# A change to a kernel

A Trainium2 kernel in raw Bass. Each change is traced through the code before it is run; then its result is given, and at the end why.

## The inputs

From the reference program:

~~~python
D_MODEL = 2048
BATCH = 1
SEQ = 256
DEPTH = 1
DA_HEADS = 4
DA_HD = 64
DA_W = DA_HEADS * 2 * DA_HD
SW_HEADS = 8
SW_KV = 2
SW_HD = 64
WINDOW = 128
SW_QW = SW_HEADS * SW_HD
SW_KW = SW_KV * SW_HD
MB_HEADS = 8
MB_HD = 64
MB_W = MB_HEADS * MB_HD
MB_BLOCK = 256
MB_TOPK = 3
MB_CHUNK = 32
Q_BLOCK = 128
N_BUCKETS = 32
MAX_DIST = 128
N_ATT_HEADS = DA_HEADS + SW_HEADS + MB_HEADS
N_BRANCH = 3
IN_W = 3 * DA_W + SW_QW + 2 * SW_KW + 3 * MB_W + N_BRANCH * D_MODEL
D_FF = 5632
CONV_W = 3
EPS = 1e-6
DEPTH_2 = 2
SB_HEADS = 8
SB_HEAD_DIM = 128
SB_WIDTH = SB_HEADS * SB_HEAD_DIM
POOL_WINDOWS = (2, 4, 8, 16)
POOL_GROUPS = len(POOL_WINDOWS)
POOL_WIDTH = D_MODEL - SB_WIDTH
POOL_GROUP_DIM = POOL_WIDTH // POOL_GROUPS
MIX_WIDTH = SB_WIDTH + POOL_WIDTH
EVEN_IN = 4 * SB_WIDTH + 2 * POOL_WIDTH
BLOCK_Q = 128
RWKV_HEAD_DIM = 64
RWKV_HEADS = D_MODEL // RWKV_HEAD_DIM
DECAY_LORA = 96
ICLR_LORA = 96
GN_EPS = 64e-5
L2_EPS = 1e-12
LN_EPS = 1e-5
N_EVEN = (DEPTH_2 + 1) // 2
def setup_inputs(seed=0):
    out = dict(first_inputs(seed))
    for name, value in second_inputs(seed + 1).items():
        if name != "x":
            out[name + "_2"] = value
    return out
def setup_inputs(seed=0):
    import zlib
    import numpy as np
    out = dict(_drawn_inputs(seed))
    spreads = {}
    factors = {'diff_subln_g': 3.129,
     'sinks': 5.254,
     'post_mix_g': 2.949,
     'pre_ffn_g': 3.091,
     'post_ffn_g': 4.315,
     'conv_b': 2.994,
     'od_w1_2': 8.0,
     'od_w2_2': 8.0,
     'od_a0_2': 7.562,
     'od_k_k_2': 23.03,
     'od_k_a_2': 4.981,
     'od_gn_w_2': 6.75,
     'od_gn_b_2': 25.304}
    for name, (base, spread) in spreads.items():
        noise = np.random.default_rng([zlib.crc32(name.encode()), seed]).standard_normal(out[name].shape)
        drawn = base * np.exp(spread * noise) if base else spread * noise
        out[name] = __import__('jax').numpy.asarray(drawn.astype(out[name].dtype))
    for name, factor in factors.items():
        out[name] = (out[name] * factor).astype(out[name].dtype)
    return out
~~~

## The kernel

This version passes the check below. Parts that the changes do not touch are left out, as marked.

~~~python
import math
from contextlib import ExitStack
import numpy as np
import concourse.bass as bass
from concourse import mybir
F32 = mybir.dt.float32
F32R = mybir.dt.float32r
ALU = mybir.AluOpType
ACT = mybir.ActivationFunctionType
AX = mybir.AxisListType
D = 2048
KT = D // 128
# ... lines 13 to 15 left out
PANEL = 512
EPS = 1e-6
# ... lines 18 to 77 left out
    at, out = 0, {}
# ... lines 79 to 92 left out
def build(nc, a, segments="ABCD"):
# ... lines 94 to 97 left out
    PH = 87
    def at(name, shape, dt, kb):
        return nc.alloc_sbuf_tensor_at(name, shape, dt, offset=BASE + int(kb * KB))
    semaphores = {}
    def sem(name):
        if name not in semaphores:
            semaphores[name] = ctx.enter_context(nc.semaphore(name))
        return semaphores[name]
# ... lines 106 to 113 left out
    AHEAD = 3
    X = at("X", [128, 2, D], F32, 64)
    ident = at("ident", [128, 128], F32, 80)
    gains = at("gains", [128, 128], F32, 80.5)
    conv = at("conv", [128, 4, 88], F32, 81)
    stat = at("stat", [128, 128], F32, 82.5)
    nstat = at("nstat", [128, 96], F32, 83)
    small = at("small", [128, 128], F32, 83.5)
    vec_in = at("vec_in", [128, 128], F32, 84)
    conv_in = at("conv_in", [88, 4, 128], F32, 84.5)
    PS = [ctx.enter_context(nc.psum_tensor(f"bank{i}", [128, 512], F32)) for i in range(8)]
    jobs = []
    plan = {}
# ... lines 127 to 132 left out
        plan[name] = j
# ... lines 134 to 136 left out
        for j in jobs:
            if g < j.g0 + j.panels * j.chunks:
                return j, (g - j.g0) // j.chunks, (g - j.g0) % j.chunks
        return None, 0, 0
# ... lines 141 to 146 stand in the diff
                w, k0, col, width = j.weights(p)
                if wait:
                    sp.wait_ge(sem("w_low_made"), g * 2 - 6)
                sp.dma_start(raw[slot][:, :, 0:width],
                             w[:, k0 + 4 * c:k0 + 4 * c + 4, bass.ds(col, width)]
                             ).then_inc(sem(f"raw_loaded{slot}"), 16)
            if not j.looped:
                for p in range(j.panels):
                    for c in range(j.chunks):
                        if j.name == "odd_out" and p == 0 and c == 2:
# ... lines 157 to 162 stand in the diff
                if j.g0 == 0:
                    for p in range(j.looped):
                        for c in range(j.chunks):
                            g = p * j.chunks + c
# ... lines 167 to 174 left out
    def split_high(act, u, n, width, first_uses):
        raw_half = raw[n // 2 % 4][:, 2 * (n % 2):2 * (n % 2) + 2, 0:width]
        if n % 2 == 0:
            act.wait_ge(sem(f"raw_loaded{n // 2 % 4}"), first_uses)
        if not (isinstance(u, int) and u < 4):
            act.wait_ge(sem("w_used"), u - 3)
        act.activation(wh[n % 4][:, :, 0:width], raw_half, ACT.Copy).then_inc(sem("w_high_made"), 1)
    def split_low(vec, u, n, width):
        raw_half = raw[n // 2 % 4][:, 2 * (n % 2):2 * (n % 2) + 2, 0:width]
        vec.wait_ge(sem("w_high_made"), u + 1)
        vec.tensor_tensor(wl[n % 4][:, :, 0:width], raw_half, wh[n % 4][:, :, 0:width].bitcast(F32), ALU.subtract
                          ).then_inc(sem("w_low_made"), 1)
    def split_units(eng, high, j, first, count, i=None):
        for m in range(first + AHEAD, first + AHEAD + count):
            n = 2 * j.g0 + m
            if i is None:
                w = width_of(n // 2)
                if not w or n == 2 * plan["odd_out"].g0 + AHEAD:
                    continue
                if high:
                    split_high(eng, n, n, w, 16 * (n // 8 + 1))
                else:
                    split_low(eng, n, n, w)
            else:
                per = j.looped * j.chunks
                last = j.g0 + (j.panels // j.looped - 1) * per + m // 2
                if not width_of(last):
                    raise ValueError("a looped job cannot end the stream")
                if high:
                    split_high(eng, i * (2 * per) + n, n, PANEL, i * (4 * per) + 16 * (n // 8 + 1))
                else:
                    split_low(eng, i * (2 * per) + n, n, PANEL)
    def splits(eng, high, j, g_rel, count, i=None):
        split_units(eng, high, j, 2 * g_rel, 2 * count, i)
    def split_early(eng, high):
        n = 2 * plan["odd_out"].g0 + AHEAD
        if high:
# ... lines 212 to 223 stand in the diff
        acc = [PS[2 * par + t] for t in range(2)]
        pe.wait_ge(sem("acc_free"), P + 1)
        for c in range(j.chunks):
            hi, lo, k0 = j.stationary(p_static, c)
            for half in range(2):
                n = (2 * (j.g0 + (p_static if isinstance(p_static, int) else p_static[1]) * j.chunks + c) + half) % 4
                pe.wait_ge(sem("w_low_made"), g * 2 + (2 * c + half + 1))
                for k in (2 * half, 2 * half + 1):
                    if ready is not None:
                        ready(c, k)
                    for t in range(2):
                        xh = hi[:, k0 + k, 128 * t:128 * t + 128]
                        xl = lo[:, k0 + k, 128 * t:128 * t + 128]
                        b = acc[t][:, 0:width]
                        pe.matmul(b, xh, wh[n][:, k % 2, 0:width], start=(c == 0 and k == 0), stop=False)
                        pe.matmul(b, xh, wl[n][:, k % 2, 0:width], start=False, stop=False)
                        mm = pe.matmul(b, xl, wh[n][:, k % 2, 0:width], start=False,
                                       stop=(c == j.chunks - 1 and k == 3))
# ... lines 242 to 255 stand in the diff
                r = ready_first if p == 0 else None
                panel_products(pe, j, p, j.g0 + p * j.chunks, j.p0 + p, r,
                               None if each is None else (lambda p: lambda c: each(p * j.chunks + c))(p))
                if between:
                    between(p)
            return
        if ready_first is not None:
            ready_first(None, None)
        with pe.Fori(0, j.panels // j.looped) as i:
# ... lines 265 to 279 stand in the diff
        per = j.looped * j.chunks
        with act.Fori(0, j.panels // j.looped) as i:
# ... lines 282 to 295 stand in the diff
                    post(p)
            return
        with vec.Fori(0, j.panels // j.looped) as i:
            for q in range(j.looped):
                splits(vec, False, j, q * j.chunks, j.chunks, i)
                if post:
                    post((i, q))
# ... lines 303 to 306 left out
    class Turn:
        count = high = 0
        def __init__(self, tiles, split):
            self.tiles, self.split = tiles, split
            self.first, self.first_high = Turn.count, Turn.high
# ... lines 312 to 319 stand in the diff
                pe.wait_ge(sem("turned_read"), m - 3)
            for k in range(2):
                for t in range(2):
# ... lines 323 to 330 stand in the diff
            if scale is None or scale(2 * n) is None:
                act.activation(out[:, 2 * n:2 * n + 2, :], bank[:, :], ACT.Copy
                               ).then_inc(sem("x_high_made"), 1)
            else:
# ... lines 335 to 342 stand in the diff
            if scale is None or scale(2 * n) is None:
                vec.tensor_tensor(lo[:, 2 * n:2 * n + 2, :],
                                  bank[:, :].rearrange("p (k s) -> p k s", k=2),
                                  hi[:, 2 * n:2 * n + 2, :].bitcast(F32), ALU.subtract
                                  ).then_inc(sem("turned_read"), 1)
            else:
                for k in range(2):
                    op = vec.scalar_tensor_tensor(
                        out=lo[:, 2 * n + k, :], in0=bank[:, 256 * k:256 * k + 256],
                        scalar=scale(2 * n + k), in1=hi[:, 2 * n + k, :].bitcast(F32),
                        op0=ALU.mult, op1=ALU.subtract)
                op.then_inc(sem("turned_read"), 1)
    def turned_ready(pe, turn):
        def ready(c, k):
            if c is None:
# ... lines 358 to 363 stand in the diff
        def __init__(self, col, width, n, eps):
            self.at = slice(col, col + width)
            self.n, self.eps = n, eps
            self.first = Root.count
            Root.count += 1
    Root.count = 0
    def root_vec_1(vec, r):
        vec.tensor_scalar(stat[:, r.at], stat[:, r.at], 1.0 / r.n, r.eps, ALU.mult, ALU.add
                          ).then_inc(sem("mean_made"), 1)
    def root_act(act, r):
        act.wait_ge(sem("mean_made"), r.first + 1)
        act.activation(stat[:, r.at], stat[:, r.at], ACT.Sqrt).then_inc(sem("root_made"), 1)
    def root_vec_2(vec, r):
        vec.wait_ge(sem("root_made"), r.first + 1)
        vec.reciprocal(stat[:, r.at], stat[:, r.at]).then_inc(sem("inverse_made"), 1)
        vec.wait_ge(sem("inverse_made"), r.first + 1)
    def square_sums(act, src, cols, junk, ready):
        ready()
        for t in range(2):
            op = act.activation(junk[:, t, :] if junk.shape[1] == 2 else junk[:, 0, :], src(t), ACT.Square,
                                accum_out=stat[:, cols + t:cols + t + 1])
            if t == 0 and junk.shape[1] == 1:
                op.then_inc(sem("square_half"), 1)
                SQ.act += 1
                act.wait_ge(sem("square_half"), SQ.act)
        op.then_inc(sem("squares_made"), 1)
    class SQ:
# ... lines 391 to 421 stand in the diff
    FT = at("a_feature_rows", [128, 22, S], F32, PH + 32)
    KS = at("a_k_swapped", [128, 2, 128], F32, PH + 54)
    FB = [at(f"a_bias{i}", [128, 384], F32, PH + 86 + 1.5 * i) for i in range(4)]
    PR = [at(f"a_probs{i}", [128, 384], F32, PH + 92 + 1.5 * i) for i in range(2)]
    PT = [at(f"a_probs_turned{i}", [128, 384], F32, PH + 95 + 1.5 * i) for i in range(2)]
    TM = at("a_first_map", [128, 2, 128], F32, PH + 98)
    flip = at("a_flip", [128, 128], F32, PH + 99)
    tab = at("a_table", [34, 20], F32, PH + 99.5)
    buckets = at("a_buckets", [34, 384], F32, PH + 100)
    rev = at("a_bias_rows", [20, 384], F32, PH + 101.5)
# ... lines 432 to 438 stand in the diff
    GA = at("a_gates", [128, 2, 3 * D], F32, PH + 56)
    BR = [at(f"a_branch{i}", [128, 2, PANEL], F32, PH + 104 + 4 * i) for i in range(2)]
    BG = [at(f"a_gate_bias{i}", [128, PANEL], F32, PH + 112 + 2 * i) for i in range(2)]
    MX = at("a_mix", [128, 2, D], F32, PH)
# ... lines 443 to 449 left out
    if "A" in segments:
# ... lines 451 to 461 left out
        TA_h, TA_f, TA_y, TA_m = Turn(16, True), Turn(22, False), Turn(12, True), Turn(16, True)
        RT_x, RT_sub, RT_mix = Root(0, 2, D, EPS), Root(2, 8, 128, EPS), Root(10, 2, D, EPS)
# ... lines 464 to 469 left out
        out += [("c", 12 + h, 14 + h // 2, h % 2, 18 + h // 2, V_COL["c"] + 64 * h, 64, 1536 + 64 * h)
                for h in range(8)]
        return out
    U = units()
# ... lines 474 to 479 stand in the diff
        gp.dma_start(buckets[:, :], table("buckets")[0:34, :]).then_inc(sem("a_loaded"), 16)
        for i, n in enumerate(("lam_q1", "lam_k1", "lam_q2", "lam_k2")):
            gp.dma_start(lamv[:, i, :], a[n][0].partition_broadcast(128)).then_inc(sem("a_loaded"), 16)
        gp.dma_start(sinks[:, :], a["sinks"][0].partition_broadcast(128)).then_inc(sem("a_loaded"), 16)
        gp.dma_start(subg[:, :], a["diff_subln_g"].rearrange("o p -> p o")).then_inc(sem("a_loaded"), 16)
        gp.wait_ge(sem("bias_rows_made"), 1)
        gp.dma_start(bias_rows, rev[:, :]).then_inc(sem("bias_rows_stored"), 16)
        gp.wait_ge(sem("bias_rows_stored"), 16)
        for h in range(20):
            if h >= 4:
                gp.wait_ge(sem("scores"), last_use[h - 4] + 1)
            for q, (c, w) in enumerate(((0, 128), (128, 256))):
                src = bass.AP(tensor=bias_rows.tensor, offset=384 * h + 128 * (1 - q), ap=[[1, 128], [1, w]])
                gp.dma_start(FB[h % 4][:, c:c + w], src).then_inc(sem(f"bias_loaded{h % 4}"), 16)
# ... lines 494 to 502 left out
    def ft_source(k, t):
        if k == 13:
            return KS[:, t, :]
# ... lines 506 to 519 stand in the diff
        for i in range(len(U) + 2):
            if i < len(U):
                kind, h, qt, half, kt, vc, w, oc = U[i]
                r = slice(64 * half, 64 * half + 64)
                bank = PS[4 + i % 2]
                if i == 0:
                    pe.wait_ge(sem("turned_read"), TA_f.first + 11)
# ... lines 527 to 534 left out
            if 1 <= i <= len(U):
# ... lines 536 to 539 left out
                for b in range(3):
                    tr = pe.transpose(PS[6 + n % 2][:, 128 * b:128 * b + 128], PR[n % 2][:, 128 * b:128 * b + 128],
                                      ident[:, :])
                tr.then_inc(sem("probs_transposed"), 1)
# ... lines 544 to 557 left out
        turn_pe(pe, TA_y, lambda k, t: PJ[:, t, (128 * k if k < 8 else 512 + 128 * k):(128 * k if k < 8 else 512 + 128 * k) + 128],
                y_ready)
        run_pe(pe, plan["gates"])
        run_pe(pe, plan["branches"], lambda c, k: pe.wait_ge(sem("turned_read"), TA_y.first + 6) if k == 0 else None)
        turn_pe(pe, TA_m, lambda k, t: MX[:, t, 128 * k:128 * k + 128],
# ... lines 563 to 575 stand in the diff
                act.wait_ge(sem("max_made"), MAXES[i])
                if i >= 2:
                    act.wait_ge(sem("probs_transposed"), i - 1)
                if kind == "b":
                    s = h - 4
                    act.activation(small[:, 48 + 2 * s:50 + 2 * s], nstat[:, 2 * i:2 * i + 2], ACT.Exp,
# ... lines 582 to 587 left out
            if i >= 1:
# ... lines 589 to 592 left out
                act.activation(PT[n % 2][:, :], PS[6 + n % 2][:, 0:384], ACT.Copy).then_inc(sem("probs_turned"), 1)
        for h in range(4):
            for t in range(2):
                act.wait_ge(sem("y_made"), 8)
                n = 2 * h + t
                op = act.activation(JK[:, 0, 128 * n:128 * n + 128], PJ[:, t, 128 * h:128 * h + 128], ACT.Square,
                                    accum_out=stat[:, 2 + 4 * t + h:3 + 4 * t + h])
# ... lines 600 to 606 stand in the diff
            col = b * D + n * PANEL
            act.wait_ge(sem("gate_biased"), 12)
            act.activation(GA[:, :, col:col + PANEL], GA[:, :, col:col + PANEL], ACT.Sigmoid)
            if p >= 2:
                act.wait_ge(sem("mix_made"), p - 1)
        run_act(act, jb, lambda p, t: BR[p % 2][:, t, :], free=gate)
        turn_high(act, TA_m, mh)
        run_act(act, plan["mix_out"], lambda p, t: YA[:, t, PANEL * p:PANEL * p + PANEL])
        square_sums(act, lambda t: YA[:, t, :], 10, JK,
                    lambda: act.wait_ge(sem("acc_free"), plan["mix_out"].p0 + 4 + 2))
        root_act(act, RT_mix)
    MAXES = []
    n_max = 0
    for u in U:
# ... lines 621 to 646 stand in the diff
        vec.tensor_copy(KS[:, :, 64:128], PJ[:, :, 2048:2112]).then_inc(sem("k_swapped"), 1)
        for n in range(11):
            vec.wait_ge(sem("turned"), TA_f.first + n + 1)
            q = n in (0, 1, 4, 5, 7, 8)
            m = TA_f.first + n
            vec.tensor_scalar(FT[:, 2 * n:2 * n + 2, :], PS[4 + m % 4][:, :].rearrange("p (k s) -> p k s", k=2),
                              0.125 if q else 1.0, None, ALU.mult).then_inc(sem("turned_read"), 1)
        nv = 2
        for i in range(len(U) + 2):
            if i < len(U):
# ... lines 657 to 662 left out
                if kind == "b":
                    vec.wait_ge(sem("max_made"), MAXES[i] - 1)
                    vec.tensor_scalar(nstat[:, 2 * i:2 * i + 2], nstat[:, 2 * i:2 * i + 2],
                                      small[:, 40 + h - 4:41 + h - 4], None, ALU.min).then_inc(sem("max_made"), 1)
            if i >= 2:
# ... lines 668 to 671 left out
                if kind == "b":
                    s = h - 4
                    vec.tensor_tensor(sm, sm, small[:, 48 + 2 * s:50 + 2 * s], ALU.add).then_inc(sem("a_vec"), 1)
                    nv += 1
                    vec.wait_ge(sem("a_vec"), nv)
                vec.reciprocal(sm, sm).then_inc(sem("a_vec"), 1)
                nv += 1
                vec.wait_ge(sem("a_vec"), nv)
                bank = PS[n % 2]
                if kind == "a" and half == 1:
                    vec.tensor_scalar(sm, sm, small[:, 37:38], None, ALU.mult).then_inc(sem("a_vec"), 1)
                    nv += 1
                    vec.wait_ge(sem("a_vec"), nv)
                for t in range(2):
                    src, r = bank[:, 128 * t:128 * t + w], small[:, 64 + 2 * n + t:65 + 2 * n + t]
# ... lines 687 to 695 left out
        vec.wait_ge(sem("squares_made"), 2)
# ... lines 697 to 703 left out
        def bias(p):
            P = panel_number(jg, p)
            vec.wait_ge(sem("acc_free"), P + 3)
# ... lines 707 to 713 left out
        def mix(p):
            n, b = p // 3, p % 3
            vec.wait_ge(sem("acc_free"), jb.p0 + p + 3)
# ... lines 717 to 720 left out
            else:
# ... lines 722 to 724 left out
                vec.tensor_tensor(m, m, BR[p % 2][:, :, :], ALU.add).then_inc(sem("mix_made"), 1)
# ... lines 726 to 728 left out
        vec.wait_ge(sem("squares_made"), 3)
# ... lines 730 to 733 left out
    def add_normed(vec, y, col, row, done):
# ... lines 735 to 737 left out
        for t in range(2):
            vec.wait_ge(sem(done), t + 1)
            vec.tensor_tensor(X[:, t, :], X[:, t, :], y[:, t, :], ALU.add).then_inc(sem(done), 1)
# ... lines 741 to 751 left out
    CW = at("b_taps", [128, 2, 4, 4], F32, 86.5)
# ... lines 753 to 764 left out
    def b_pool(gp):
        gp.wait_ge(sem("mix_added"), 4) if "A" in segments else gp.wait_ge(sem("x_loaded"), 16)
        gp.dma_start(XKEPT, X[:, :, :]).then_inc(sem("x_kept"), 16)
        gp.wait_ge(sem("ff_low_made"), ROUNDS)
        gp.wait_ge(sem("x_kept"), 16)
        gp.dma_start(X[:, :, :], XKEPT).then_inc(sem("x_back"), 16)
        gp.dma_start(RB[:, :], a["post_ffn_g"][0].partition_broadcast(128)).then_inc(sem("ffn_gain_loaded"), 16)
    def b_pe(pe):
        turn_pe(pe, TB_h, lambda k, t: BN[:, t, 128 * k:128 * k + 128], lambda n: pe.wait_ge(sem("b_normed"), 1))
        j = plan["up"]
        turned_ready(pe, TB_h)(None, None)
        def turn_up(i, q, first=False):
            pe.wait_ge(sem("acc_free"), i * 2 + (j.p0 + q + 3))
            for b in range(2):
# ... lines 779 to 781 left out
                for k in range(2):
                    for t in range(2):
                        f = 2 * b + k
                        tr = pe.transpose(bank[:, 256 * k + 128 * t:256 * k + 128 * t + 128],
                                          UP[q][:, t, 128 * f:128 * f + 128], ident[:, :])
                tr.then_inc(sem("up_turned"), 1)
# ... lines 788 to 802 left out
        run_pe(pe, plan["down"], lambda c, k: pe.wait_ge(sem("ff_low_made"), c + 1) if k == 0 else None)
    def b_act(act):
        square_sums(act, lambda t: X[:, t, :], 12, JB,
                    lambda: act.wait_ge(sem("mix_added"), 4) if "A" in segments else act.wait_ge(sem("x_loaded"), 16))
# ... lines 807 to 815 left out
        def last_tap(i, q):
            act.wait_ge(sem("taps_ready"), i * 2 + (q + 1))
            for b in range(2):
                act.wait_ge(sem("up_turned"), i * 4 + (2 * q + b + 1))
                for k in range(2):
                    f = 2 * b + k
                    op = act.activation(CV[q][:, f, :], PS[4 + 2 * q + b][:, 256 * k:256 * k + 256], ACT.Identity,
                                        scale=CW[:, q, 2, f:f + 1], bias=CW[:, q, 3, f:f + 1])
# ... lines 824 to 827 left out
        def high(i):
            act.wait_ge(sem("ff_made"), i + 1)
            act.activation(fh[:, bass.ds(i * 4, 4), :], CV[1][:, :, :], ACT.Copy).then_inc(sem("ff_high_made"), 1)
# ... lines 831 to 859 left out
        square_sums(act, lambda t: YB[:, t, :], 14, JB2, lambda: act.wait_ge(sem("acc_free"), jd.p0 + 4 + 2))
        root_act(act, RT_f)
    JB2 = at("b_squares_out", [128, 1, D], F32, PH + 24)
    def b_vec(vec):
        vec.wait_ge(sem("squares_made"), SQB)
# ... lines 865 to 871 left out
        def panel(i, q, first=0, count=4):
            at = q * 4 + first
            splits(vec, False, j, at, count, i) if not isinstance(i, int) else splits(vec, False, j, i * 8 + at, count)
        def taps(i, q, free):
            if free:
                vec.wait_ge(sem("last_tap"), i * 4 + (2 * q - 2))
            src = conv[:, :, bass.ds(i * 4 + 44 * q, 4)]
            vec.tensor_copy(CW[:, q, :, :], src).then_inc(sem("taps_ready"), 1)
            vec.wait_ge(sem("taps_ready"), i * 2 + (q + 1))
        def older_taps(i, q, between=None):
            for b in range(2):
# ... lines 883 to 885 left out
                for k in range(2):
                    f = 2 * b + k
                    for lag in (1, 2):
                        src = PS[4 + 2 * q + b][:, 256 * k:256 * k + 256 - lag]
# ... lines 890 to 900 left out
        def low(i):
            vec.wait_ge(sem("ff_high_made"), i + 1)
            vec.tensor_tensor(fl[:, bass.ds(i * 4, 4), :], CV[1][:, :, :], fh[:, bass.ds(i * 4, 4), :].bitcast(F32),
                              ALU.subtract).then_inc(sem("ff_low_made"), 1)
        def gate(i, free, between=None):
            taps(i, 0, free)
            older_taps(i, 0, between)
        def value(i, free, between=None):
# ... lines 909 to 931 left out
        vec.wait_ge(sem("squares_made"), SQB + 1)
# ... lines 933 to 942 left out
    SP = [at(f"c_softplus{i}", [128, 384], F32, PH + 96 + 1.5 * i) for i in range(2)]
# ... lines 944 to 949 left out
    before = at("c_before", [128, 128], F32, PH + 116)
# ... lines 951 to 965 left out
    def c_ready(e):
        if "B" in segments:
            e.wait_ge(sem("ffn_added"), 4)
        else:
            e.wait_ge(sem("x_loaded"), 16)
# ... lines 971 to 978 left out
        gp.dma_start(before[:, :], table("before")).then_inc(sem("c_loaded"), 16)
# ... lines 980 to 991 left out
    def c_pe(pe):
        turn_pe(pe, TC_x, lambda k, t: X[:, t, 128 * k:128 * k + 128], lambda n: c_ready(pe))
        run_pe(pe, plan["even_qkv"], turned_ready(pe, TC_x))
        def rows(n):
            if n == 0:
                pe.wait_ge(sem("acc_free"), plan["even_qkv"].p0 + 6 + 2)
            m = TC_f.first + n
            pe.wait_ge(sem("turned_read"), m - 3)
            for k in (2 * n, 2 * n + 1):
                for t in range(2):
                    tr = pe.transpose(PS[4 + m % 4][:, 256 * (k % 2) + 128 * t:256 * (k % 2) + 128 * t + 128],
                                      PC[:, t, 128 * k:128 * k + 128], ident[:, :])
            tr.then_inc(sem("turned"), 1)
        def scores(h):
            if h == 0:
                pe.wait_ge(sem("turned_read"), TC_f.first + 8)
# ... lines 1008 to 1014 left out
        def logs(n):
            bank, sp = PS[4 + n % 2], SP[n % 2]
# ... lines 1017 to 1032 left out
        def pool_sums(g):
            bank = PS[7]
            if g == 0:
                pe.wait_ge(sem("acc_free"), plan["even_rest"].p0 + 4 + 2)
# ... lines 1037 to 1054 left out
        def each(c):
            if c < STICK_AT:
                rows(2 * c)
                rows(2 * c + 1)
            for step, first in ((scores, STICK_AT), (logs, STICK_AT + 2), (values, STICK_AT + 4)):
                if head_at(c, first) is not None:
                    step(head_at(c, first))
            if c >= POOL_AT:
                g, odd = divmod(c - POOL_AT, 2)
                (pool_products if odd else pool_sums)(g)
# ... lines 1065 to 1069 left out
    def c_act(act):
# ... lines 1071 to 1087 left out
        def each(c):
            if c % 4 == 0 and c // 4 in (1, 2, 5):
                act.preload_act_table_set("natural_log_exp_and_others")
            for step, first in ((softplus, STICK_AT + 1), (weights, STICK_AT + 3)):
                if head_at(c, first) is not None:
                    step(head_at(c, first))
# ... lines 1094 to 1098 left out
    def c_vec(vec):
# ... lines 1100 to 1106 left out
                              128 ** -0.5 if n < 4 else 1.0, None, ALU.mult).then_inc(sem("turned_read"), 1)
        mask = before[:, :].unsqueeze(1).to_broadcast([128, 2, 128])
        def softplus(i):
            if i == 0:
                vec.wait_ge(sem("c_loaded"), 16 * 13)
            sp = SP[i % 2]
# ... lines 1113 to 1121 left out
            vec.wait_ge(sem("acc_free"), freed + 1 + n // 4)
# ... lines 1123 to 1137 left out
            vec.wait_ge(sem("acc_free"), freed + 5 + g // 2)
            vec.tensor_tensor(pool_out(g), pool_out(g), PC[:, :, 5120 + 256 * g:5120 + 256 * g + 256], ALU.mult
                              ).then_inc(sem("mixed_made"), 1)
        def each(c):
            if 1 <= c <= 4:
                rows(2 * c - 2)
                rows(2 * c - 1)
            for step, first in ((softplus, STICK_AT + 1), (gated_head, STICK_AT + 5)):
                if head_at(c, first) is not None:
                    step(head_at(c, first))
            if c > POOL_AT:
                g, odd = divmod(c - POOL_AT, 2)
                if odd:
                    pooled(g)
                else:
                    scaled(g - 1)
# ... lines 1154 to 1173 left out
        vec.wait_ge(sem("acc_free"), job.p0 + job.panels + 2)
# ... lines 1175 to 1214 left out
    GW = 256
# ... lines 1216 to 1228 left out
    tk, tw, ta, tq, tr, te, tn, tb = [at(f"d_t{i}", [128, 2, GW], F32, PH + 74 + 2 * i) for i in range(8)]
# ... lines 1230 to 1303 left out
    def group_loads(sp):
        for par in range(2):
# ... lines 1306 to 1308 left out
        for n in range(GROUPS):
            cols = slice(GW * n, GW * n + GW)
# ... lines 1311 to 1334 left out
    def prep_pe(pe, n, part):
        par = n % 2
# ... lines 1337 to 1367 left out
    def prep_act(act, n, part):
        par = n % 2
# ... lines 1370 to 1395 left out
    def prep_pool(gp, n, part):
        par = n % 2
# ... lines 1398 to 1417 left out
    def prep_vec(vec, n, part):
        par = n % 2
# ... lines 1420 to 1455 left out
    def score_pe(pe, n, part):
        par = n % 2
# ... lines 1458 to 1504 left out
    def level_act(act, n, k, stage):
        if stage == "T":
            for t in range(2):
                await_step(act, "level_pe", f"{k}T{t}", n)
                act.activation(XT[n % 2][t][:, :, :], level_bank(t), ACT.Copy).then_inc(sem("level_act"), 1)
# ... lines 1510 to 1538 left out
    def state_pe(pe, n, step):
        par = n % 2
# ... lines 1541 to 1564 left out
        if step == "s":
# ... lines 1566 to 1568 left out
            begun = set()
# ... lines 1570 to 1635 left out
    def state_vec(vec, n, step):
        par = n % 2
# ... lines 1638 to 1702 left out
    def post_act(act, n, part):
        par = n % 2
# ... lines 1705 to 1710 left out
    def post_vec(vec, n, part):
        par = n % 2
# ... lines 1713 to 1731 left out
    def post_pool(gp, n, part):
        par = n % 2
# ... lines 1734 to 1746 left out
    def d_ready(e):
        if "C" in segments:
            e.wait_ge(sem("even_normed"), 2)
        else:
            e.wait_ge(sem("x_loaded"), 16)
# ... lines 1752 to 1754 left out
    def d_pool(gp):
        d_ready(gp)
        gp.dma_start(XKEPT2, X[:, :, :]).then_inc(sem("x_kept2"), 16)
# ... lines 1758 to 1760 left out
        for k, name in enumerate(GEMMS):
            j = plan["odd_" + name]
            for p in range(4):
                gp.wait_ge(sem("acc_free"), j.p0 + p + 3)
                gp.dma_start(kept[k].rearrange("(t p) d -> p t d", p=128)[:, :, PANEL * p:PANEL * p + PANEL],
                             DS[p % 2][:, :, :]).then_inc(sem(f"rkvg_stored{p % 2}"), 16)
        for par in range(2):
            gp.wait_ge(sem(f"rkvg_stored{par}"), 16 * 8)
        first = tables["level0"][0]
# ... lines 1770 to 1780 left out
        gp.dma_start(X[:, :, :], XKEPT2).then_inc(sem("x_back2"), 16)
        for i, nm in enumerate(("ln_g_2", "ln_b_2")):
            gp.dma_start(LD[:, i, :], a[nm][1].partition_broadcast(128)).then_inc(sem("d_norm_loaded"), 16)
    def d_pe(pe):
# ... lines 1785 to 1791 left out
        for n, name in enumerate(GEMMS):
            run_pe(pe, plan["odd_" + name], (lambda n: lambda c, k: pe.wait_ge(sem("mix_low_made"), 4 * n + c + 1)
# ... lines 1794 to 1801 left out
    def d_act(act):
        def high(n, i):
            k = slice(4 * i, 4 * i + 4)
            act.wait_ge(sem("mixed"), 4 * (0, 3, 4, 5)[n] + i + 1)
            act.activation(dh[n % 2][:, k, :], MT[:, k, :], ACT.Copy).then_inc(sem("mix_high_made"), 1)
        for n in range(8):
            m = TD_x.first + n
            act.wait_ge(sem("turned"), m + 1)
            act.activation(xT[:, 2 * n:2 * n + 2, :], PS[4 + m % 4][:, :].rearrange("p (k s) -> p k s", k=2), ACT.Copy
                           ).then_inc(sem("turned_read"), 1)
# ... lines 1812 to 1815 left out
        def free(p):
            if stores[0] >= 2:
                act.wait_ge(sem(f"rkvg_stored{p % 2}"), 16 * (stores[0] // 2))
            stores[0] += 1
# ... lines 1820 to 1823 left out
        for n, name in enumerate(GEMMS):
            def post(p, n=n):
                if n == 0 and p in (1, 2):
                    lora(p - 1)
            def each(c, n=n):
                first = 12 if n == 0 else 5
                if n < 3 and first <= c < first + 4:
                    high(n + 1, c - first)
# ... lines 1832 to 1838 left out
    def d_vec(vec):
        def shift(i):
            k = slice(4 * i, 4 * i + 4)
            vec.wait_ge(sem("turned_read"), TD_x.first + 2 * i + 2)
# ... lines 1843 to 1866 left out
        for n, name in enumerate(GEMMS):
            def each(c, n=n):
                if n == 0:
                    if c < 12:
                        mixed("wak"[c // 4], c % 4)
                    else:
                        low(1, c - 12)
                elif n < 3 and c < 4:
                    mixed(GEMMS[n + 1], c)
                elif n < 3 and 5 <= c < 9:
                    low(n + 1, c - 5)
# ... lines 1878 to 1885 left out
    with nc.Block() as block:
        @block.sync
        def _(sp):
            load_weights(sp)
            name, n = last[segments[-1]]
            sp.wait_ge(sem(name), n)
            sp.dma_start(OUTR, X[:, :, :]).then_inc(sem("stored"), 16)
            sp.wait_ge(sem("stored"), 16)
        @block.tensor
        def _(pe):
            start_pe(pe)
            for s in segments:
                segs[s][0](pe)
# ... lines 1899 to 1911 stand in the diff
        def _(gp):
            for s in segments:
                segs[s][3](gp)
    ctx.close()
INPUTS = ["x", "rel_bias_table", "w_in", "b_gate", "lam_q1", "lam_k1", "lam_q2", "lam_k2", "diff_subln_g",
          "sinks", "w_oa", "w_ob", "w_oc", "w_out", "pre_mix_g", "post_mix_g", "pre_ffn_g", "post_ffn_g",
# ... lines 1918 to 1937 left out
~~~

## The check

Each version is built for the chip and then run in the instruction-level simulator with its race detector on. The run must end, and the outputs must be finite and agree with the reference within bounds. A version can fail by a data race, a semaphore race, a deadlock, NaN or inf, wrong values, a read of memory that it has not written, or a refusal by the build. The simulator fills memory that was never written with NaN and refuses most reads of bytes that still belong to an earlier tile.

## Change 1, to the kernel above

~~~diff
--- before.py
+++ after.py
@@ -141,6 +141,15 @@
     def width_of(g):
         j, p, _ = chunk_of(g)
         return 0 if j is None else j.weights(p)[3]
+    def load_x(sp, n):
+        if n == 1:
+            sp.wait_ge(sem("x_loaded0"), 16)
+        if n >= 2:
+            sp.wait_ge(sem(f"raw_loaded{n - 2}"), 16)
+        cols = slice(PANEL * n, PANEL * n + PANEL)
+        sp.dma_start(X[:, :, cols], XR[:, :, cols]).then_inc(sem(f"x_loaded{n}"), 16)
+        if n >= 1:
+            sp.wait_ge(sem(f"raw_loaded{n - 1}"), 16)
     def load_weights(sp):
         for j in jobs:
             def one(p, g, c, wait=True, slot=0):
@@ -157,6 +166,8 @@
                             group_loads(sp)
                             await_step(sp, "post_pool", "out", GROUPS - 1)
                         g = j.g0 + p * j.chunks + c
+                        if g < 4:
+                            load_x(sp, g)
                         one(p, g, c, g >= 4, g % 4)
             else:
                 first = 0
@@ -212,12 +223,11 @@
             split_high(eng, n, n, PANEL, 16 * (n // 8 + 1))
         else:
             split_low(eng, n, n, PANEL)
-    def splits_begin(eng, high):
-        for n in range(AHEAD):
-            if high:
-                split_high(eng, n, n, width_of(n // 2), 16)
-            else:
-                split_low(eng, n, n, width_of(n // 2))
+    def split_begin(eng, high, n):
+        if high:
+            split_high(eng, n, n, width_of(n // 2), 16)
+        else:
+            split_low(eng, n, n, width_of(n // 2))
     def panel_products(pe, j, p_static, g, P, ready=None, each=None):
         width = j.weights(p_static)[3]
         par = (j.p0 + (p_static if isinstance(p_static, int) else p_static[1])) % 2
@@ -242,14 +252,18 @@
                 mm.then_inc(sem("w_used"), 1)
             if each is not None:
                 each(c)
-    def evacuate(act, j, p_static, g_end, out, free=None, f=ACT.Copy):
+    def evacuate(act, j, p_static, g_end, out, free=None, f=ACT.Copy, scale=None):
         width = j.weights(p_static)[3]
         par = (j.p0 + (p_static if isinstance(p_static, int) else p_static[1])) % 2
         if free is not None:
             free()
         act.wait_ge(sem("w_used"), g_end * 2)
-        act.activation(out(0), PS[2 * par][:, 0:width], f)
-        act.activation(out(1), PS[2 * par + 1][:, 0:width], f).then_inc(sem("acc_free"), 1)
+        for t in range(2):
+            if scale is None:
+                op = act.activation(out(t), PS[2 * par + t][:, 0:width], f)
+            else:
+                op = act.activation(out(t), PS[2 * par + t][:, 0:width], f, scale=scale(t))
+        op.then_inc(sem("acc_free"), 1)
     def run_pe(pe, j, ready_first=None, between=None, each=None):
         if not j.looped:
             for p in range(j.panels):
@@ -265,15 +279,23 @@
             for q in range(j.looped):
                 panel_products(pe, j, (i, q), i * (j.looped * j.chunks) + (j.g0 + q * j.chunks),
                                i * j.looped + (j.p0 + q))
-    def run_act(act, j, out, free=None, post=None, each=None, f=lambda p: ACT.Copy):
+    def chunk_splits(eng, high, j, c, lead):
+        if lead and c < 4:
+            split_units(eng, high, j, 2 * c, 1)
+            lead(c)
+            split_units(eng, high, j, 2 * c + 1, 1)
+        else:
+            splits(eng, high, j, c, 1)
+    def run_act(act, j, out, free=None, post=None, each=None, f=lambda p: ACT.Copy, scale=None, lead=None, begun=0):
         if not j.looped:
             for p in range(j.panels):
                 for c in range(p * j.chunks, (p + 1) * j.chunks):
-                    splits(act, True, j, c, 1)
+                    if c >= begun:
+                        chunk_splits(act, True, j, c, lead)
                     if each:
                         each(c)
                 evacuate(act, j, p, j.g0 + (p + 1) * j.chunks, lambda t: out(p, t),
-                         None if free is None else lambda: free(p), f(p))
+                         None if free is None else lambda: free(p), f(p), scale)
                 if post:
                     post(p)
             return
@@ -282,14 +304,15 @@
             for q in range(j.looped):
                 splits(act, True, j, q * j.chunks, j.chunks, i)
                 evacuate(act, j, (i, q), i * per + (j.g0 + (q + 1) * j.chunks),
-                         lambda t: out((i, q), t), None if free is None else lambda: free((i, q)))
+                         lambda t: out((i, q), t), None if free is None else lambda: free((i, q)), scale=scale)
                 if post:
                     post((i, q))
-    def run_vec(vec, j, post=None, each=None):
+    def run_vec(vec, j, post=None, each=None, lead=None, begun=0):
         if not j.looped:
             for p in range(j.panels):
                 for c in range(p * j.chunks, (p + 1) * j.chunks):
-                    splits(vec, False, j, c, 1)
+                    if c >= begun:
+                        chunk_splits(vec, False, j, c, lead)
                     if each:
                         each(c)
                 if post:
@@ -312,8 +335,8 @@
             Turn.count += tiles // 2
             Turn.high += tiles // 2 if split else 0
     Turn.count = Turn.high = 0
-    def turn_pe(pe, turn, src, ready):
-        for n in range(turn.tiles // 2):
+    def turn_pe(pe, turn, src, ready, pairs=None):
+        for n in pairs or range(turn.tiles // 2):
             m = turn.first + n
             ready(n)
             if m >= 4:
@@ -323,8 +346,8 @@
                     tr = pe.transpose(PS[4 + m % 4][:, 256 * k + 128 * t:256 * k + 128 * t + 128],
                                       src(2 * n + k, t), ident[:, :])
             tr.then_inc(sem("turned"), 1)
-    def turn_high(act, turn, out, scale=None):
-        for n in range(turn.tiles // 2):
+    def turn_high(act, turn, out, scale=None, pairs=None):
+        for n in pairs or range(turn.tiles // 2):
             m = turn.first + n
             act.wait_ge(sem("turned"), m + 1)
             bank = PS[4 + m % 4]
@@ -335,8 +358,8 @@
                 act.activation(out[:, 2 * n, :], bank[:, 0:256], ACT.Copy, scale=scale(2 * n))
                 act.activation(out[:, 2 * n + 1, :], bank[:, 256:512], ACT.Copy,
                                scale=scale(2 * n + 1)).then_inc(sem("x_high_made"), 1)
-    def turn_low(vec, turn, hi, lo, scale=None):
-        for n in range(turn.tiles // 2):
+    def turn_low(vec, turn, hi, lo, scale=None, pairs=None):
+        for n in pairs or range(turn.tiles // 2):
             m = turn.first + n
             vec.wait_ge(sem("x_high_made"), turn.first_high + n + 1)
             bank = PS[4 + m % 4]
@@ -358,6 +381,15 @@
                 pe.wait_ge(sem("turned_read"), turn.first + turn.tiles // 2)
             elif k % 2 == 0:
                 pe.wait_ge(sem("turned_read"), turn.first + 2 * c + k // 2 + 1)
+        return ready
+    def pairs_of(c):
+        return (2 * c, 2 * c + 1)
+    def turned_between(pe, turn, turn_more):
+        def ready(c, k):
+            if k % 2 == 0:
+                pe.wait_ge(sem("turned_read"), turn.first + 2 * c + k // 2 + 1)
+            if k == 2 and c < 3:
+                turn_more(c + 1)
         return ready
     class Root:
         count = 0
@@ -391,31 +423,20 @@
         act = 0
     XR = a["x"].rearrange("o (t p) d -> p (o t) d", p=128)
     def start_act(act):
-        act.dma_start(X[:, :, :], XR).then_inc(sem("x_loaded"), 16)
         act.dma_start(ident[:, :], table("ident")).then_inc(sem("start_loaded"), 16)
         for n, (name, rows) in enumerate((("pre_mix_g", 16), ("pre_ffn_g", 16))):
             act.dma_start(vec_in[16 * n:16 * n + 16, :], a[name].rearrange("o (k p) -> (o k) p", p=128)
                           ).then_inc(sem("start_loaded"), 16)
         act.dma_start(vec_in[32:128, :], a["od_mu_2"].rearrange("o i (k p) -> (o i k) p", p=128)
                       ).then_inc(sem("start_loaded"), 16)
-        for i in range(3):
-            act.dma_start(conv_in[:, i, :], a["conv_w"][0, i, :].rearrange("(k p) -> k p", p=128)
-                          ).then_inc(sem("start_loaded"), 16)
-        act.dma_start(conv_in[:, 3, :], a["conv_b"][0, :].rearrange("(k p) -> k p", p=128)
-                      ).then_inc(sem("start_loaded"), 16)
     def start_pe(pe):
-        pe.wait_ge(sem("start_loaded"), 16 * 8)
-        pe.transpose(PS[4][:, 0:128], vec_in[:, :], ident[:, :])
-        for i in range(4):
-            tr = pe.transpose(PS[5][:, 88 * i:88 * i + 88], conv_in[:, i, :], ident[0:88, 0:88])
-        tr.then_inc(sem("gains_turned"), 1)
+        pe.wait_ge(sem("start_loaded"), 16 * 4)
+        pe.transpose(PS[4][:, 0:128], vec_in[:, :], ident[:, :]).then_inc(sem("gains_turned"), 1)
         pe.wait_ge(sem("gains_ready"), 1)
     def start_vec(vec):
         vec.memset(small[:, :], 0.0).then_inc(sem("acc_free"), 2)
         vec.wait_ge(sem("gains_turned"), 1)
-        vec.tensor_copy(gains[:, :], PS[4][:, 0:128])
-        vec.tensor_copy(conv[:, :, :], PS[5][:, 0:352].rearrange("p (i k) -> p i k", i=4)
-                        ).then_inc(sem("gains_ready"), 1)
+        vec.tensor_copy(gains[:, :], PS[4][:, 0:128]).then_inc(sem("gains_ready"), 1)
     xh = at("a_h_high", [128, KT, S], F32R, PH)
     xl = at("a_h_low", [128, KT, S], F32R, PH + 16)
     PJ = at("a_proj", [128, 2, 3840], F32, PH + 56)
@@ -432,7 +453,6 @@
     lamv = at("a_lambdas", [128, 4, 64], F32, PH + 103)
     sinks = at("a_sinks", [128, 8], F32, PH + 99.625)
     subg = at("a_subln", [128, 1], F32, PH + 99.75)
-    XN = at("a_normed", [128, 2, D], F32, PH + 56)
     JK = at("a_squares", [128, 1, D], F32, PH + 104)
     yh = at("a_y_high", [128, 12, S], F32R, PH + 32)
     yl = at("a_y_low", [128, 12, S], F32R, PH + 44)
@@ -474,6 +494,12 @@
     heads = [u[1] for u in U]
     last_use = {h: max(i for i, u in enumerate(U) if u[1] == h) for h in heads}
     def a_pool(gp):
+        gp.wait_ge(sem("x_loaded0"), 16)
+        for i in range(3):
+            gp.dma_start(conv_in[:, i, :], a["conv_w"][0, i, :].rearrange("(k p) -> k p", p=128)
+                         ).then_inc(sem("a_loaded"), 16)
+        gp.dma_start(conv_in[:, 3, :], a["conv_b"][0, :].rearrange("(k p) -> k p", p=128)
+                     ).then_inc(sem("a_loaded"), 16)
         gp.dma_start(flip[:, :], table("flip")).then_inc(sem("a_loaded"), 16)
         gp.dma_start(tab[0:32, :], a["rel_bias_table"]).then_inc(sem("a_loaded"), 16)
         gp.dma_start(tab[32:34, :], table("marks")[32:34, :]).then_inc(sem("a_loaded"), 16)
@@ -506,14 +532,23 @@
         col = 128 * k if k < 8 else 1536 + 128 * (k - 8) if k < 12 else 2048 if k == 12 else 2304 + 128 * (k - 14)
         return PJ[:, t, col:col + 128]
     def a_pe(pe):
-        turn_pe(pe, TA_h, lambda k, t: XN[:, t, 128 * k:128 * k + 128], lambda n: pe.wait_ge(sem("x_normed"), 1))
-        pe.wait_ge(sem("a_loaded"), 16 * 10)
-        pe.matmul(PS[3][0:20, 0:384], tab[:, :], buckets[:, :], start=True, stop=True).then_inc(sem("bias_product"), 1)
-        pe.wait_ge(sem("bias_rows_made"), 1)
-        run_pe(pe, plan["qkv"], turned_ready(pe, TA_h))
+        def turn_more(c):
+            turn_pe(pe, TA_h, lambda k, t: X[:, t, 128 * k:128 * k + 128],
+                    lambda n: pe.wait_ge(sem(f"x_loaded{n // 2}"), 16), pairs_of(c))
+        def tables_turned(p):
+            if p == 0:
+                pe.wait_ge(sem("a_loaded"), 16 * 14)
+                pe.matmul(PS[4][0:20, 0:384], tab[:, :], buckets[:, :], start=True, stop=True
+                          ).then_inc(sem("bias_product"), 1)
+                for i in range(4):
+                    tr = pe.transpose(PS[5][:, 88 * i:88 * i + 88], conv_in[:, i, :], ident[0:88, 0:88])
+                tr.then_inc(sem("conv_turned"), 1)
+        turn_more(0)
+        run_pe(pe, plan["qkv"], turned_between(pe, TA_h, turn_more), tables_turned)
         jq = plan["qkv"]
         def ft_ready(n):
             pe.wait_ge(sem("acc_free"), jq.p0 + jq.panels + 2)
+            pe.wait_ge(sem("conv_ready"), 1)
             if n == 6:
                 pe.wait_ge(sem("k_swapped"), 1)
         turn_pe(pe, TA_f, ft_source, ft_ready)
@@ -563,13 +598,28 @@
                 lambda n: pe.wait_ge(sem("mix_made"), 3 * (n // 2 + 1)))
         run_pe(pe, plan["mix_out"], turned_ready(pe, TA_m))
     def a_act(act):
-        act.wait_ge(sem("x_loaded"), 16)
-        square_sums(act, lambda t: X[:, t, :], 0, JK, lambda: None)
-        root_act(act, RT_x)
-        turn_high(act, TA_h, xh, lambda k: gains[:, k:k + 1])
-        act.wait_ge(sem("lam_sums"), 1)
-        act.activation(small[:, 34:36], small[:, 32:34], ACT.Exp).then_inc(sem("lam_exps"), 1)
-        run_act(act, plan["qkv"], lambda p, t: PJ[:, t, PANEL * p:PANEL * p + (PANEL if p < 7 else 256)])
+        def turn_more(c):
+            turn_high(act, TA_h, xh, lambda k: gains[:, k:k + 1], pairs_of(c))
+        def lead(c):
+            if c < 3:
+                turn_more(c + 1)
+        def each(c):
+            if c == 3:
+                for n in range(4):
+                    act.wait_ge(sem(f"x_loaded{n}"), 16)
+                square_sums(act, lambda t: X[:, t, :], 0, JK, lambda: None)
+                root_act(act, RT_x)
+                act.wait_ge(sem("inverse_made"), RT_x.first + 1)
+            if c == 6:
+                act.wait_ge(sem("lam_sums"), 1)
+                act.activation(small[:, 34:36], small[:, 32:34], ACT.Exp).then_inc(sem("lam_exps"), 1)
+        turn_high(act, TA_h, xh, lambda k: gains[:, k:k + 1], (0,))
+        split_begin(act, True, 0)
+        turn_high(act, TA_h, xh, lambda k: gains[:, k:k + 1], (1,))
+        split_begin(act, True, 1)
+        split_begin(act, True, 2)
+        run_act(act, plan["qkv"], lambda p, t: PJ[:, t, PANEL * p:PANEL * p + (PANEL if p < 7 else 256)],
+                each=each, scale=lambda t: stat[:, t:t + 1], lead=lead)
         for i in range(len(U) + 1):
             if i < len(U):
                 kind, h, qt, half, kt, vc, w, oc = U[i]
@@ -600,7 +650,8 @@
         op.then_inc(sem("squares_made"), 1)
         root_act(act, RT_sub)
         turn_high(act, TA_y, yh, lambda k: small[:, 36:37] if k < 4 else None)
-        run_act(act, plan["gates"], lambda p, t: GA[:, t, bass.ds((p[0] * 2 + p[1]) * PANEL, PANEL)])
+        run_act(act, plan["gates"], lambda p, t: GA[:, t, bass.ds((p[0] * 2 + p[1]) * PANEL, PANEL)],
+                scale=lambda t: stat[:, t:t + 1])
         jb = plan["branches"]
         def gate(p):
             n, b = p // 3, p % 3
@@ -621,26 +672,39 @@
         n_max += 2 if u[0] == "b" else 1
         MAXES.append(n_max)
     def a_vec(vec):
-        vec.wait_ge(sem("squares_made"), 1)
-        root_vec_1(vec, RT_x)
-        root_vec_2(vec, RT_x)
-        for t in range(2):
-            op = vec.tensor_scalar(XN[:, t, :], X[:, t, :], stat[:, t:t + 1], None, ALU.mult)
-        op.then_inc(sem("x_normed"), 1)
-        turn_low(vec, TA_h, xh, xl, lambda k: gains[:, k:k + 1])
-        vec.wait_ge(sem("bias_product"), 1)
-        vec.tensor_copy(rev[:, :], PS[3][0:20, 0:384]).then_inc(sem("bias_rows_made"), 1)
-        vec.tensor_tensor(lamv[:, 0, :], lamv[:, 0, :], lamv[:, 1, :], ALU.mult)
-        vec.tensor_tensor(lamv[:, 2, :], lamv[:, 2, :], lamv[:, 3, :], ALU.mult).then_inc(sem("a_vec"), 1)
-        vec.wait_ge(sem("a_vec"), 1)
-        vec.tensor_reduce(small[:, 32:34], lamv[:, 0:3:2, :], AX.X, ALU.add).then_inc(sem("lam_sums"), 1)
-        vec.tensor_scalar(small[:, 36:37], subg[:, :], 0.8, None, ALU.mult)
-        vec.tensor_scalar(small[:, 40:48], sinks[:, :], -1.0, None, ALU.mult)
-        vec.wait_ge(sem("lam_exps"), 1)
-        vec.scalar_tensor_tensor(out=small[:, 37:38], in0=small[:, 35:36], scalar=-0.2, in1=small[:, 34:35],
-                                 op0=ALU.add, op1=ALU.subtract).then_inc(sem("a_vec"), 1)
-        vec.wait_ge(sem("a_vec"), 2)
-        run_vec(vec, plan["qkv"])
+        def turn_more(c):
+            turn_low(vec, TA_h, xh, xl, lambda k: gains[:, k:k + 1], pairs_of(c))
+        def lead(c):
+            if c < 3:
+                turn_more(c + 1)
+        def each(c):
+            if c == 3:
+                vec.wait_ge(sem("squares_made"), 1)
+                root_vec_1(vec, RT_x)
+                root_vec_2(vec, RT_x)
+            if c == 5:
+                vec.wait_ge(sem("bias_product"), 1)
+                vec.tensor_copy(rev[:, :], PS[4][0:20, 0:384]).then_inc(sem("bias_rows_made"), 1)
+                vec.wait_ge(sem("conv_turned"), 1)
+                vec.tensor_copy(conv[:, :, :], PS[5][:, 0:352].rearrange("p (i k) -> p i k", i=4)
+                                ).then_inc(sem("conv_ready"), 1)
+                vec.tensor_tensor(lamv[:, 0, :], lamv[:, 0, :], lamv[:, 1, :], ALU.mult)
+                vec.tensor_tensor(lamv[:, 2, :], lamv[:, 2, :], lamv[:, 3, :], ALU.mult).then_inc(sem("a_vec"), 1)
+                vec.wait_ge(sem("a_vec"), 1)
+                vec.tensor_reduce(small[:, 32:34], lamv[:, 0:3:2, :], AX.X, ALU.add).then_inc(sem("lam_sums"), 1)
+                vec.tensor_scalar(small[:, 36:37], subg[:, :], 0.8, None, ALU.mult)
+                vec.tensor_scalar(small[:, 40:48], sinks[:, :], -1.0, None, ALU.mult)
+            if c == 8:
+                vec.wait_ge(sem("lam_exps"), 1)
+                vec.scalar_tensor_tensor(out=small[:, 37:38], in0=small[:, 35:36], scalar=-0.2, in1=small[:, 34:35],
+                                         op0=ALU.add, op1=ALU.subtract).then_inc(sem("a_vec"), 1)
+                vec.wait_ge(sem("a_vec"), 2)
+        turn_low(vec, TA_h, xh, xl, lambda k: gains[:, k:k + 1], (0,))
+        split_begin(vec, False, 0)
+        turn_low(vec, TA_h, xh, xl, lambda k: gains[:, k:k + 1], (1,))
+        split_begin(vec, False, 1)
+        split_begin(vec, False, 2)
+        run_vec(vec, plan["qkv"], each=each, lead=lead)
         jq = plan["qkv"]
         vec.wait_ge(sem("acc_free"), jq.p0 + jq.panels + 2)
         vec.tensor_copy(KS[:, :, 0:64], PJ[:, :, 2112:2176])
@@ -1899,13 +1963,11 @@
         @block.scalar
         def _(act):
             start_act(act)
-            splits_begin(act, True)
             for s in segments:
                 segs[s][1](act)
         @block.vector
         def _(vec):
             start_vec(vec)
-            splits_begin(vec, False)
             for s in segments:
                 segs[s][2](vec)
         @block.gpsimd
~~~

### Trace

1. Hunks in order.
 - `load_x` on SP: four X column DMAs, semaphores `x_loaded0..3`, waits on `x_loaded0` and `raw_loaded0..2`.
 - `one` is preceded by `load_x` for g < 4.
 - `splits_begin` becomes `split_begin` for one unit.
 - `evacuate`, `run_act` and `run_vec` gain `scale`, `lead` and `begun`; `chunk_splits` is new.
 - The turn helpers gain `pairs`; `turned_between` is new.
 - `start_act` loses X and conv_in; `start_pe` and `start_vec` lose conv.
 - XN is removed; `a_pool` loads conv_in.
 - `a_pe`: turns interleaved with qkv, bias product in PS[4], conv in PS[5].
 - `a_act` and `a_vec`: interleaved turns, root at c == 3, tables at c == 5, 6, 8; gates take `scale`.
 - The block functions drop the early splits.

2. SP by hand. g=0: X cols 0:512, then raw0. g=1: waits `x_loaded0` 16, issues X1, waits `raw_loaded0` 16, issues raw1. g=2: waits `raw_loaded0`, issues X2, waits `raw_loaded1`, issues raw2. g=3: waits `raw_loaded1`, issues X3, waits `raw_loaded2`, issues raw3. Each waits only for a DMA already issued. g=4 waits `w_low_made` 2, which frees slot 0. Every completion wait is on a full 16 with one DMA in flight on its semaphore.

3. Does PE read X before it lands? Pair n covers columns 256n to 256n+255, and the wait is `x_loaded{n // 2}`: pairs 0,1 use X0 and pairs 6,7 use X3. This matches the 512-column DMAs.

4. Could the interleave of PE, ScalarE and VectorE close a cycle?
 - Start: PE turns pairs 0 and 1 into PS[4], PS[5]. ScalarE does pair 0, unit 0, pair 1, units 1, 2; VectorE follows in the same order.
 - PE chunk 0: half 0 wants `w_low_made` 1 and `turned_read` 1. Half 1 wants 2 and 2, then at k=2 turns pairs 2, 3.
 - ScalarE c=0: unit 3 (u < 4, no `w_used` wait), pairs 2, 3 (`turned` 4), unit 4, which waits `w_used` 1, given by half 0.

5. Middle trips. c=1: unit 5 waits `w_used` 2; pairs 4, 5 come from PE chunk 1 at k=2, which needs `w_low_made` 4 (unit 3) and `turned_read` 4 (pairs 2, 3); unit 6 waits `w_used` 3. c=2: unit 7 waits 4; pairs 6, 7 need PE at `w_low_made` 6 (unit 5); unit 8 waits `w_used` 5 and `raw_loaded0` 32. c=3: units 9, 10 wait 6 and 7, and PE chunk 3 half 0 needs only unit 6. `turned_between` turns more only for c < 3, matching `lead`. No cycle.

6. Are the turn banks reused safely? Pair m goes to PS[4 + m % 4] and waits `turned_read` m-3 from m=4, so pair 4 waits for pair 0's read. `x_high_made` precedes VectorE's read of the same bank, so the two readers are ordered. The open qkv groups sit in PS[0..3], so the transposes' clears of written-bits touch other banks.

7. Root at c == 3. ScalarE waits all four `x_loaded`, squares X into JK (PH+104 to 112, above lamv's end at 104) and increments `squares_made` to 1. VectorE, after its c=3 splits, makes the mean; ScalarE takes the root; VectorE makes the inverse; ScalarE waits `inverse_made` 1. Both engines emitted units 9 and 10 beforehand, so neither holds the other. The first evacuation comes after that wait, so `stat[:, 0:2]` is ready.

8. Is the arithmetic equal? xh and xl now hold x·gain without the row factor. The row factor is per token, which is the partition of the product, so `scale=lambda t: stat[:, t:t + 1]` on output half t is correct. qkv takes it; gates take it before `bias` waits on `acc_free` and works on the result. Branches read y and mix_out reads mh, so they need none. Later roots write columns 2 to 9 and 10, 11, leaving 0 and 1 for gates. A Copy with a pointer scale is already used by `turn_high`, and ScalarE may read PSUM.

9. Tables. `a_loaded` counts conv 4, flip 1, tab 2, buckets 1, lambdas 4, sinks 1, subg 1: 14, equal to `16 * 14`. PE waits after panel 0; gp's DMAs need only `x_loaded0`. Gp then waits `bias_rows_made`, after all 14 are issued.

10. Does VectorE's `bias_product` wait at c == 5 block PE? Panel 0 needs units 0 to 7. ScalarE's panel 0 evacuation needs `w_used` 8, while unit 14 of c=5 needs `w_used` 11, that is PE chunk 5 half 0. PE chunks 4 and 5 lie after `tables_turned`, which waits for no VectorE step. Panel 1 needs `acc_free` 2, given by the memset. At c=6 ScalarE waits `lam_sums`, made at VectorE c=5; at c=8 VectorE waits `lam_exps`, already issued. This also opens.

11. PS[4], PS[5] around the tables: chunk 3 at k=2 waited `turned_read` 8, so every turn read is over. VectorE reads PS[4] after `bias_product` and PS[5] after `conv_turned`. The next writer is TA_f, whose `ft_ready` waits `conv_ready`. The rev copy of PS[4] precedes the conv copy on VectorE; the Trainium skill gives strict FIFO for that queue ("PSUM — Partial Sum Buffer"). That alone might be doubted as a completion order, but before TA_f PE has passed qkv units whose `w_low_made` increments come from later VectorE instructions waiting on other engines. Nothing printed leaves this pair loose.

12. Memory and first reads. PJ ends at PH+86, where FB starts; tables sit from PH+98 up, clear of xh and xl. lamv, sinks and subg are read after `bias_product`, itself behind `a_loaded`. lamv's products are followed by `a_vec` 1 before the reduce, and `a_vec` still reaches 2 as `nv = 2` expects. `conv` is read in segment B, ordered through `conv_ready` to PE and back.

13. Removed waits. `start_loaded` now has four DMAs (ident, two gain vectors, od_mu) and PE waits 64. `x_loaded` remains only for builds without segment A. Gains reach ScalarE through `gains_ready`, PE, then `turned`. `pairs=(0,)` is truthy, so it is not replaced by the full range.

14. Weighing. No fault found. The riskiest new access is the reuse of PS[4], PS[5] for the tables while VectorE still reads them; `pe.wait_ge(sem("conv_ready"), 1)` closes it at the next write. The interleaved splits and turns open at each trip traced. Residual risk lies in left-out lines and in tolerance. The forecast is a pass.

Verdict before the run: it passes the check (chance of passing: 88 in 100).

### Result

The version passed the check.

## Why change 1 passed

A near version failed with a semaphore race:

~~~text
SemaphoreRace: PE (I-1157) waits for semaphore $100 x_loaded >= 32, which can be met by SP (I-218) (incremented it to 32) and also by SP (I-218) (incremented it to 32), SP (I-226) (incremented it to 64): on hardware the wait may pass after either.
~~~

From that version to this one:

~~~diff
--- before.py
+++ after.py
@@ -144,9 +144,9 @@
     def load_x(sp, n):
         if n == 1:
-            sp.wait_ge(sem("x_loaded"), 16)
+            sp.wait_ge(sem("x_loaded0"), 16)
         if n >= 2:
             sp.wait_ge(sem(f"raw_loaded{n - 2}"), 16)
         cols = slice(PANEL * n, PANEL * n + PANEL)
-        sp.dma_start(X[:, :, cols], XR[:, :, cols]).then_inc(sem("x_loaded"), 16)
+        sp.dma_start(X[:, :, cols], XR[:, :, cols]).then_inc(sem(f"x_loaded{n}"), 16)
         if n >= 1:
             sp.wait_ge(sem(f"raw_loaded{n - 1}"), 16)
@@ -495,5 +495,5 @@
     last_use = {h: max(i for i, u in enumerate(U) if u[1] == h) for h in heads}
     def a_pool(gp):
-        gp.wait_ge(sem("x_loaded"), 16)
+        gp.wait_ge(sem("x_loaded0"), 16)
         for i in range(3):
             gp.dma_start(conv_in[:, i, :], a["conv_w"][0, i, :].rearrange("(k p) -> k p", p=128)
@@ -535,5 +535,5 @@
         def turn_more(c):
             turn_pe(pe, TA_h, lambda k, t: X[:, t, 128 * k:128 * k + 128],
-                    lambda n: pe.wait_ge(sem("x_loaded"), 16 * (n // 2 + 1)), pairs_of(c))
+                    lambda n: pe.wait_ge(sem(f"x_loaded{n // 2}"), 16), pairs_of(c))
         def tables_turned(p):
             if p == 0:
@@ -606,5 +606,7 @@
         def each(c):
             if c == 3:
-                square_sums(act, lambda t: X[:, t, :], 0, JK, lambda: act.wait_ge(sem("x_loaded"), 64))
+                for n in range(4):
+                    act.wait_ge(sem(f"x_loaded{n}"), 16)
+                square_sums(act, lambda t: X[:, t, :], 0, JK, lambda: None)
                 root_act(act, RT_x)
                 act.wait_ge(sem("inverse_made"), RT_x.first + 1)
~~~

The weak point is the arrival of X in four column DMAs. For n = 1 `load_x` waits for the first, but for n = 2 and 3 it waits only for `raw_loaded0` and `raw_loaded1`, so X1 can still be in flight when X2 is issued, and X2 when X3 is issued. This version gives each DMA its own semaphore, `.then_inc(sem(f"x_loaded{n}"), 16)`, and PE waits `sem(f"x_loaded{n // 2}")` for 16. Only DMA n can meet that wait, and pairs 2n and 2n+1 read exactly its 512 columns.

The near version counted all four on `x_loaded`, with PE waiting `16 * (n // 2 + 1)`. The message names PE's wait for 32, reachable by I-218 alone or by I-218 with I-226; likely those are X1's DMA and a later X DMA. The rule comes from the message, and the DMA skill page agrees: engines of one DMA finish independently, so DMAs in flight together need a semaphore each where a wait counts only some of them, or a later one can fill an earlier one's count. PE could then transpose columns 512 to 1023 before all had landed. Whether a chip would show stale data is not run.

The kernel before the change loaded X with one DMA. The reordered splits, turns and table work also ended cleanly in this run.

The trace in hindsight. The forecast was right. Steps 2 and 3 decided it: a full 16 on a semaphore with one DMA in flight, and pairs matched to column blocks.

Step 13 is false: "`x_loaded` remains only for builds without segment A". `c_ready` waits on it when "B" is absent and `d_ready` when "C" is absent, even with A present. The default "ABCD" takes none of these. These numbers recount correctly: 14 loads on `a_loaded`, `w_used` 11 for unit 14, `turned_read` 8 at chunk 3.

The pass settles, for the simulator, the doubt of step 11 over PS[4] and the interleaving of steps 4, 5 and 10.

To carry over. When one DMA is split into several that can be in flight together, check that each partial wait names a semaphore that only its own DMA increments, or that every increment it does not count is ordered after the wait or after the increments it counts, and that the columns read match that DMA.
